# A change to a kernel

A Trainium2 kernel in Tile. Each change is traced through the code before it is run; then its result is given, and at the end why.

## The inputs

From the reference program:

~~~python
D_MODEL = 1024
BATCH = 1
SEQ = 1024
DEPTH = 1
DEC_BATCH = 8
DEC_SEQ = 8
PAST_LEN = 2048
PAGE_SIZE = 128
N_META = 16
D_FF = 2816
DN_DK = 128
DN_DV = 128
DN_HEADS = D_MODEL // DN_DV
DN_CONV = 4
DN_CHUNK = 64
SWA_HD = 128
SWA_HEADS = D_MODEL // SWA_HD
SWA_KV_HEADS = SWA_HEADS // 4
SWA_GROUP = SWA_HEADS // SWA_KV_HEADS
WINDOW = 128
SWA_BLOCK = 128
RMS_EPS = 1e-6
L2_EPS = 1e-6
DN_QK_W = DN_HEADS * DN_DK
DN_V_W = DN_HEADS * DN_DV
DN_CONV_W = 2 * DN_QK_W + DN_V_W
SWA_Q_W = SWA_HEADS * SWA_HD
SWA_KV_W = SWA_KV_HEADS * SWA_HD
IN_SIZES = (DN_CONV_W, DN_V_W, DN_HEADS, DN_HEADS, SWA_Q_W, SWA_KV_W, SWA_KV_W, D_MODEL, D_MODEL)
D_IN = sum(IN_SIZES)
kernel_name = 'hybrid_gdn_swa_macaron_step'
~~~

The reference program's inputs, by name, type and shape:

~~~text
x_prompt: float32 [1, 1024, 1024]
x_sample: float32 [8, 8, 1024]
state_dn_conv: float32 [1, 8, 3, 3072]
state_dn_ssm: float32 [1, 8, 8, 128, 128]
cache_swa_meta_k: float32 [1, 8, 16, 2, 128]
cache_swa_meta_v: float32 [1, 8, 16, 2, 128]
cache_swa_k: float32 [1, 8, 128, 2, 128]
cache_swa_v: float32 [1, 8, 128, 2, 128]
meta_tokens: float32 [16, 1024]
ffn1_norm_pre: float32 [1, 1024]
ffn1_norm_post: float32 [1, 1024]
ffn1_w_gate: float32 [1, 1024, 2816]
ffn1_w_up: float32 [1, 1024, 2816]
ffn1_w_down: float32 [1, 2816, 1024]
mix_norm_pre: float32 [1, 1024]
mix_norm_post: float32 [1, 1024]
w_in: float32 [1, 1024, 7696]
dn_conv_w: float32 [1, 4, 3072]
dn_a_log: float32 [1, 8]
dn_dt_bias: float32 [1, 8]
dn_norm_w: float32 [1, 128]
swa_sinks: float32 [1, 8]
w_out: float32 [1, 1024, 1024]
ffn2_norm_pre: float32 [1, 1024]
ffn2_norm_post: float32 [1, 1024]
ffn2_w_gate: float32 [1, 1024, 2816]
ffn2_w_up: float32 [1, 1024, 2816]
ffn2_w_down: float32 [1, 2816, 1024]
~~~

## The kernel

This version passes the check below. Parts that the changes do not touch are left out, as marked.

~~~python
import itertools
from contextlib import ExitStack, contextmanager
import numpy as np
import concourse.bass as bass
import concourse.tile as tile
from concourse import mybir
F32 = mybir.dt.float32
F32R = mybir.dt.float32r
BF16 = mybir.dt.bfloat16
AF = mybir.ActivationFunctionType
ALU = mybir.AluOpType
AX = mybir.AxisListType
PSUM = bass.MemoryType.PSUM
DRAM = bass.MemoryType.DRAM
P = 128
D = 1024
KD = D // P
DFF = 2816
NF = DFF // P
NTOK = 1104
EPS = 1e-6
TILES = [(t * 128, 128) for t in range(8)] + [(1024, 80)]
CHUNKS = [(0, 512), (512, 256), (768, 336)]
CW = 512
CHUNK_TILES = [(0, 1, 2, 3), (4, 5), (6, 7, 8)]
WHOLE = tuple((i, 0, n) for i, (_, n) in enumerate(CHUNKS))
PIECES = ((0, 0, 256), (0, 256, 256)) + WHOLE[1:]
WHERE = [(i, TILES[t][0] - CHUNKS[i][0]) for i in range(3) for t in CHUNK_TILES[i]]
def f32(ap):
    return ap.bitcast(F32)
class Ctx:
    def __init__(self, tc):
        self.tc, self.nc = tc, tc.nc
        self.n = 0
    def name(self, s):
        self.n += 1
        return f"{s}_{self.n}"
    def pool(self, es, name, bufs=1, space=None, side="left"):
        kw = {"bufs": bufs}
        if space is not DRAM:
            kw["side"] = side
        if space is not None:
            kw["space"] = space
        if space is not DRAM:
            kw["reuse_waits"] = "tile"
        return es.enter_context(self.tc.tile_pool(name=name, **kw))
    def t(self, pool, shape, dt=F32, tag=None, bufs=None):
        kw = {} if bufs is None else {"bufs": bufs}
        return pool.tile(shape, dt, tag=tag, name=self.name(tag), **kw)
def late_load(c, dst, src):
    c.tc.keep_in_program_order(c.nc.sync.dma_start(dst, src))
def bcast_rows(ap, n=P):
    return bass.AP(tensor=ap.tensor, offset=ap.offset, ap=[[0, n]] + [list(x) for x in ap.ap])
def rstd(c, pool, x, n, scale, eps, tag, dump=None):
    nc = c.nc
    r = c.t(pool, [P, 1], tag="r" + tag, bufs=2)
    if dump is None:
        dump = c.t(pool, [P, D], BF16, tag="dump", bufs=1)
    nc.scalar.activation(dump[:n], x[:n], AF.Square, accum_out=r[:n])
    nc.gpsimd.tensor_scalar(out=r[:n], in0=r[:n], scalar1=scale, scalar2=eps, op0=ALU.mult, op1=ALU.add)
    nc.gpsimd.tensor_tensor(out=r[:n], in0=r[:n], in1=c.mhalf[:n, 0:1], op=ALU.pow)
    return r
def normed(c, pool, x, n, g, dump=None):
    r = rstd(c, pool, x, n, 1.0 / D, EPS, "n", dump)
    c.nc.vector.scalar_tensor_tensor(out=x[:n], in0=x[:n], scalar=r[:n, 0:1], in1=g[:n], op0=ALU.mult, op1=ALU.mult)
# ... lines 66 to 71 left out
    ps = c.t(psum, [P, KD, P], tag="tr")
# ... lines 73 to 78 left out
def to_chunk(c, xT, t):
    col = WHERE[t][1]
    def evac(ps):
        n = ps.shape[2]
        for k in range(0, KD, 4):
            hi, lo = (x[:, k:k + 4, col:col + n] for x in xT)
            c.nc.scalar.copy(hi, ps[:, k:k + 4])
            c.nc.vector.tensor_tensor(out=lo, in0=ps[:, k:k + 4], in1=f32(hi), op=ALU.subtract)
    return evac
def mm3_steps(nc, ps, w, x, k_range, first=True, last=True):
    n = len(k_range)
    for i, (wh, wl, xh, xl) in enumerate((*w(k), *x(k)) for k in k_range):
        nc.tensor.matmul(ps, wh, xh, start=first and i == 0, stop=False)
        yield
        nc.tensor.matmul(ps, wh, xl, start=False, stop=False)
        yield
        nc.tensor.matmul(ps, wl, xh, start=False, stop=last and i == n - 1)
        yield
def mm3(*args):
    drain(mm3_steps(*args))
def drain(steps):
    for _ in steps:
        pass
def weave(*streams):
    order = sorted((a + (b - a) * (i + 0.5) / n, j) for j, (g, a, b, n) in enumerate(streams) for i in range(n))
    for _, j in order:
        next(streams[j][0], None)
    for g, *_ in streams:
        drain(g)
def chained(*gens):
    for g in gens:
        yield from g
def steps_of(g, n):
    return itertools.islice(g, n)
def new_chunk(c, pool, i):
    return tuple(c.t(pool, [P, KD, CHUNKS[i][1]], F32R, tag=f"x{x}{i}") for x in "hl")
FAST = ((0, 0), (0, 1), (1, 0))
class Ffn:
    def __init__(self, c, names, I, ntok, h_d, plain):
        self.c, self.nc, self.h_d, self.plain = c, c.nc, h_d, plain
        wg, wu, wd = (I[n] for n in names)
        self.src = {"g": wg, "u": wu, "d": wd}
        self.half = ntok // 2
        self.tail = self.half - 512
        self.parts = ((0, 256), (256, self.half))
        self.rows = [P] * 8 + [2 * self.tail]
        self.X = {p: [None, None] for p in range(1, 8)}
        self.st, self.ready, self.early, self.fin, self.late = {}, {}, {}, {}, iter(())
        self.urgent = {(1, "g")}
    def x_tiles(self, pool, p, parts):
        for i in parts:
            lo, hi = self.parts[i]
            self.X[p][i] = tuple(self.c.t(pool, [P, 4, hi - lo], F32R, tag=f"x{p}{i}{x}") for x in "hl")
    def place(self, psum, p, i, o, src, n):
        c, nc = self.c, self.nc
        ps = c.t(psum, [P, 4, P], tag="tr")
        for k in range(4):
            nc.tensor.transpose(ps[:, k, :n], src[:n, k * P:(k + 1) * P], c.ident[:n, :n])
        hi, lo = (x[:, :, o:o + n] for x in self.X[p][i])
        nc.scalar.copy(hi, ps[:, :, :n])
        nc.vector.tensor_tensor(out=lo, in0=ps[:, :, :n], in1=f32(hi), op=ALU.subtract)
    def where(self, t):
        return (1, 256, self.tail) if t == 8 else (t % 4 // 2, t % 2 * P, P)
    def left(self, psum, x, t):
        i, o, n = self.where(t)
        for p, h in ((1, 0), (2, 512)):
            self.place(psum, p, i, o, x[:, h:h + 512], n)
            yield
    def right(self, pool, psum, x, y, t):
        nc = self.nc
        i, o, n = self.where(t)
        x1, x2, y1, y2 = x[:n, 0:512], x[:n, 512:], y[:n, 0:512], y[:n, 512:]
        s = self.c.t(pool, [P, 512], tag="sum", bufs=2)[:n]
        op = lambda e, out, a, b, o: e.tensor_tensor(out=out, in0=a, in1=b, op=o)
        op(nc.vector, s, y1, y2, ALU.add)
        op(nc.vector, y1, x1, y1, ALU.subtract)
        op(nc.gpsimd, x1, s, x1, ALU.subtract)
        op(nc.gpsimd, x2, x2, x1, ALU.subtract)
        for p, src in ((4, y2), (5, s), (7, y1), (6, x1), (3, x2)):
            self.place(psum, p, i, o, src, n)
            yield
    def raw(self, kind, fs, names):
        b = [{} for _ in fs]
        for name in names:
            r, s = int(name[0]) - 1, int(name[1]) - 1
            if kind == "d":
                r, s = s, r
            for x, f in zip(b, fs):
                x[name] = self.c.t(self.rawp, [P, 512], tag="raw")
                self.nc.sync.dma_start(x[name].rearrange("p (k t) -> p k t", t=P),
                                       self.src[kind][f + s * (NF // 2)][:, 4 * r:4 * r + 4])
        return b
    def difference(self, b, name, x, y):
        if name not in b:
            b[name] = self.c.t(self.tp, [P, 512], tag="T")
            self.nc.vector.tensor_tensor(out=b[name], in0=b[x], in1=b[y], op=ALU.subtract)
        return b[name]
    def w_op(self, b, p, key=None):
        if key in self.ready:
            return self.ready.pop(key)
        c, nc, made = self.c, self.nc, lambda *a: self.difference(b, *a)
        if p == 4:
            s = b["T2"]
            nc.vector.tensor_tensor(out=s, in0=b["21"], in1=s, op=ALU.subtract)
        elif p == 7:
            s = made("T3", "22", "12")
        elif p == 5:
            s = made("T1", "12", "11")
        elif p == 6:
            made("T1", "12", "11")
            s = made("T2", "22", "T1")
        else:
            s = b[{1: "11", 2: "21", 3: "22"}[p]]
        return self.w_split(self.wp, s)
    def w_split(self, pool, s):
        hi, lo = (self.c.t(pool, [P, 512], F32R, tag=f"w{x}") for x in "hl")
        self.nc.scalar.copy(hi, s)
        self.nc.gpsimd.tensor_tensor(out=lo, in0=s, in1=f32(hi), op=ALU.subtract)
        return hi, lo
    def ahead(self, pool, tag):
        for kind in "gu":
            r = f32(self.c.t(pool, [P, KD, P], F32R, tag=tag))
            self.nc.sync.dma_start(r, self.src[kind][0])
            r = r.rearrange("p k t -> p (k t)")
            for p, name in ((1, "11"), (2, "21")):
                b = {name: r[:, 512 * (p - 1):512 * p]}
                self.ready[0, kind, p] = self.w_op(b, p)
    def view(self, ps, parts):
        return ps[:, 256 + self.parts[parts[0]][0]:256 + self.parts[parts[-1]][1]]
    def cols(self, a, parts):
        return a[:, self.parts[parts[0]][0]:self.parts[parts[-1]][1]]
    def product(self, ps, w, p, parts, first):
        for k in range(4):
            for a, b in FAST:
                for i in parts:
                    self.nc.tensor.matmul(self.view(ps, (i,)), w[a][:, k * P:(k + 1) * P], self.X[p][i][b][:, k, :],
                                          start=first and k + a + b == 0, stop=k == 3 and a == 1, skip_group_check=not first)
                yield
    def v(self, tag):
        return self.c.t(self.vp[tag], [P, self.half], tag=tag)
    def gate_up(self, f, kind, prods, b, parts=(0, 1), a_bank="A"):
        c, nc = self.c, self.nc
        st = self.st.setdefault((f, kind), {})
        for p in prods:
            w = self.w_op(b, p, (f, kind, p)) if (p, "w") not in st else st[p, "w"]
            if len(parts) == 1:
                st[p, "w"] = w
            bank = {1: a_bank, 2: a_bank, 6: "B", 7: "B", 4: "B", 5: "C", 3: "C"}[p]
            first = p not in (2, 3)
            if bank == "B" or first and bank not in st:
                st[bank] = self.c.t(self.pb[bank], [P, 1024], tag=bank)
            yield from self.product(st[bank], w, p, parts, first)
            ps, sl = self.view(st[bank], parts), lambda a: self.cols(a, parts)
            if p == 1:
                if "s" not in st:
                    st["s"] = self.v("s" + kind)
                nc.scalar.copy(sl(st["s"]), ps)
            elif p == 2:
                if kind == "g":
                    if f not in self.h11:
                        self.h11[f] = self.v("g11")
                    nc.scalar.activation(sl(self.h11[f]), ps, AF.Silu)
                else:
                    h = sl(self.h11[f])
                    nc.vector.tensor_tensor(out=h, in0=h, in1=ps, op=ALU.mult)
            else:
                out, x = {6: ("u2", "s"), 7: ("s", "u2"), 4: ("s", "s"), 3: ("u2", "u2"), 5: (None, None)}[p]
                if out:
                    if out not in st:
                        st[out] = self.v(out + kind)
                    add = nc.vector.tensor_tensor(out=st[out], in0=st[x], in1=ps, op=ALU.add)
                    if p == 6 and (f, kind) in self.urgent:
                        c.tc.keep_in_program_order(add)
                if p == 7:
                    st["u3"] = self.v("u3" + kind)
                    nc.vector.tensor_tensor(out=st["u3"], in0=st["s"], in1=self.view(st["C"], parts), op=ALU.add)
            if len(parts) == 2 and p != 6:
                next(self.late, None)
    def hidden(self, f):
        c, nc = self.c, self.nc
        g, u = self.st[f, "g"], self.st[f, "u"]
        op = lambda out, x, y, o: nc.vector.tensor_tensor(out=out, in0=x, in1=y, op=o)
        stores = []
        def times(key):
            nc.gpsimd.tensor_tensor(out=g[key], in0=g[key], in1=u[key], op=ALU.mult)
            return g[key]
        def split(p, s):
            hs = c.t(self.hsp, [P, 2, self.half], F32R, tag="hs")
            if f == NF // 2 - 1 and p not in (1, 4):
                nc.vector.tensor_copy(hs[:, 0], s)
            else:
                nc.scalar.copy(hs[:, 0], s)
            op(hs[:, 1], s, f32(hs[:, 0]), ALU.subtract)
            stores.append((self.h_d[f, p - 1].rearrange("p (x t) -> p x t", x=2), f32(hs)))
        def store(queue=nc.sync if f == NF // 2 - 1 else nc.scalar):
            for x in stores:
                queue.dma_start(*x)
            stores.clear()
        h11 = self.h11.pop(f)
        split(1, h11)
        h22 = times("u3")
        yield
        store(nc.scalar)
        split(4, h22)
        h21 = times("s")
        yield
        store(nc.scalar)
        h12 = times("u2")
        if f in self.plain:
            split(8, h21)
            yield
            store()
            split(2, h12)
            yield
            store()
            yield
            return
        s1, s2 = self.v("S1"), self.v("S2")
        op(s1, h21, h22, ALU.add)
        split(5, s1)
        yield
        store()
        op(s2, s1, h11, ALU.subtract)
        split(6, s2)
        yield
        store()
        split(2, h12)
        op(h21, h11, h21, ALU.subtract)
        yield
        store()
        split(7, h21)
        op(s2, h12, s2, ALU.subtract)
        yield
        store()
        split(3, s2)
        yield
        store()
        yield
    def open_sums(self, es, side):
        c = self.c
        one = c.pool(es, "act0", bufs=2, side=side)
        self.vp = {t: one for t in ("sg", "su", "g11")}
        self.h11 = {}
    def open_rest(self, es, side):
        two = self.c.pool(es, "act1", side=side)
        self.vp.update({t: two for t in ("u2g", "u3g", "u2u", "u3u", "S1", "S2")})
        self.hsp = self.c.pool(es, "hs", bufs=4, side=side)
    def start(self, f, split):
        b = self.early.pop(f, None) or {k: {} if (f, k, 1) in self.ready else self.raw(k, (f,), ("11", "21"))[0]
                                        for k in "gu"}
        for parts in ((0,), (1,)) if split else ((0, 1),):
            for p in (1, 2):
                for kind in "gu":
                    yield from self.gate_up(f, kind, (p,), b[kind], parts, "A" if kind == "g" else "C")
        for kind in "gu":
            for key in ("A", "C", (1, "w"), (2, "w")):
                self.st[f, kind].pop(key, None)
    def up(self, started):
        for f in range(NF // 2):
            for kind in "gu":
                b, = self.raw(kind, (f,), ("11", "12", "22", "21"))
                for p in (6, 5, 7, 4, 3) if f < started else (1, 6, 5, 7, 2, 4, 3):
                    drain(self.gate_up(f, kind, (p,), b))
                    if kind == "g" and p in (7, 4, 3):
                        key = {7: "u3", 4: "s", 3: "u2"}[p]
                        st = self.st[f, kind]
                        self.nc.scalar.activation(st[key], st[key], AF.Silu)
                    if kind == "u" and p == 7 and f < started or p == 2 and kind == "u":
                        drain(self.late)
                        self.late = self.hidden(f)
                        next(self.late)
    def values(self, hbp, group, p):
        hb = [self.c.t(hbp, [P, 2, self.half], F32R, tag="hb") for _ in group]
        for x, f in zip(hb, group):
            self.nc.sync.dma_start(f32(x), self.h_d[f, p - 1].rearrange("p (x t) -> p x t", x=2))
        return hb
    def turns(self, ds, items, parts):
        ps = {}
        for d in ds:
            self.psy.append(self.psy.pop(0))
            ps[d] = self.c.t(self.psy[-1], [P, 1024], tag="y")
        for j, (w, hb) in enumerate(items):
            for d in ds:
                for x, y in FAST:
                    for i in parts:
                        lo, hi = self.parts[i]
                        self.nc.tensor.matmul(self.view(ps[d], (i,)), w[x][:, d * P:(d + 1) * P], hb[:, y, lo:hi],
                                              start=j + x + y == 0, stop=j == len(items) - 1 and x == 1)
        for d in ds:
            yield d, self.view(ps[d], parts)
    def down(self, groups, accp, hbp):
        c, nc = self.c, self.nc
        acc = self.acc = {p: c.t(q, [P, 4, self.half], tag=f"acc{p}") for q, ps in accp for p in ps}
        dve = lambda out, x, y: nc.vector.tensor_tensor(out=out, in0=x, in1=y, op=ALU.add)
        pool = lambda out, x, y: nc.gpsimd.tensor_tensor(out=out, in0=x, in1=y, op=ALU.add)
        part = lambda p, d, parts: self.cols(acc[p][:, d], parts)
        both = (0, 1)
        for vi, group in enumerate(groups[:-1]):
            got, ahead = {}, iter(())
            if vi == 0:
                runs = (1, 2, 3, 6, 5, 7, 4)
# ... lines 380 to 409 left out
        def beside(n):
            for op, p, q in adds[n]:
                for d in range(4):
                    op(part(p, d, both), part(p, d, both), part(q, d, both))
        def block(q, column, hb, ds, parts):
            items = [(x, y) for row, h in zip("12", hb) for x, y in zip(w[row + column], h)]
            for d, v in self.turns(ds, items, parts):
                dve(part(q, d, parts), part(q, d, parts), v)
                yield
# ... lines 419 to 425 left out
        for i in range(2):
            for q, column in ((4, "1"), (5, "2")):
                for ds in ((0, 1), (2,), (3,)) if i == 0 and q == 4 else ((0,), (1,), (2,), (3,)):
                    yield from block(q, column, second, ds, (i,))
    def end(self, psum, pool, t, finish):
# ... lines 431 to 436 left out
        ps = c.t(psum, [P, KD, P], tag="tr")
        for d in range(KD):
            q = ((2, 3) if t < 4 else (4, 5))[d // 4]
            src = tl[:, d // 2, d % 2] if t == 8 else a[q][:, d % 4, t % 4 * P:t % 4 * P + P]
            nc.tensor.transpose(ps[:n, d, :], src, c.ident)
        self.fin[t] = finish(t, n, ps.rearrange("p k t -> p (k t)"), pool, psum)
        next(self.fin[t])
    def spare(self, pool, t):
        if t % 4 < 2:
            return self.c.t(pool, [P, D], tag="y")
        return self.acc[1].rearrange("p d t -> p (d t)")[:, t % 4 * D - 2 * D:t % 4 * D - D]
    def left_over(self, t, own):
        if t < 4 or t == 8:
            return own
        return self.acc[2 if t < 6 else 3].rearrange("p d t -> p (d t)")[:, t % 2 * D:t % 2 * D + D]
    def tail_steps(self, psum, pool, finish, what):
        for t in what:
            if t is None:
                pass
            elif isinstance(t, tuple):
                next(self.fin[t[0]], None)
            else:
                self.end(psum, pool, t, finish)
            yield
def post_add(c, pool, y, n, g, res, dump):
    nc = c.nc
    r = rstd(c, pool, y, n, 1.0 / D, EPS, "p", dump)
    nc.vector.scalar_tensor_tensor(out=y[:n], in0=y[:n], scalar=r[:n, 0:1], in1=g[:n], op0=ALU.mult, op1=ALU.mult)
    nc.gpsimd.tensor_tensor(out=y[:n], in0=y[:n], in1=res[:n], op=ALU.add)
def post_norm(c, pool, src, y, n, g, res):
    r = rstd(c, pool, src, n, 4.0 / D, 4.0 * EPS, "p")
    c.nc.vector.tensor_tensor(out=y[:n], in0=src[:n], in1=g[:n], op=ALU.mult)
    c.nc.vector.scalar_tensor_tensor(out=y[:n], in0=y[:n], scalar=r[:n, 0:1], in1=res[:n], op0=ALU.mult, op1=ALU.add)
# ... lines 470 to 484 left out
def load_x(c, dst, t, I):
    if t < 8:
        late_load(c, dst, I["x_prompt"][0, t * P:(t + 1) * P, :])
    else:
        late_load(c, dst[0:64], I["x_sample"].rearrange("b s d -> (b s) d"))
        late_load(c, dst[64:80], I["meta_tokens"])
def ba_weights(c, pool, I):
    raw = c.t(pool, [P, KD, 16], tag="baraw", bufs=1)
    late_load(c, raw, I["w_ba"])
    w = c.t(pool, [P, KD, 32], F32R, tag="ba", bufs=1)
    c.nc.scalar.copy(w[:, :, 0:16], raw)
    c.nc.gpsimd.tensor_tensor(out=w[:, :, 16:32], in0=raw, in1=f32(w[:, :, 0:16]), op=ALU.subtract)
    return w
NEG = -1e30
PADW = 1131
S0C, M0C = 1027, 1115
H = 8
C_IDENT, C_TRI, C_TRI8, C_BLK8, C_TRIQ, C_MNEG, C_MNEG8 = (i * P for i in range(7))
C_SMASK = 7 * P
C_BASE = C_SMASK + 8
C_BASE0 = C_BASE + 272
C_SBIAS = C_BASE0 + 144
C_W = C_SBIAS + 304
# ... lines 508 to 510 left out
    live = (r < 80)
    same = (seq[:, None] == seq[None, :]) & live[:, None] & live[None, :]
# ... lines 513 to 539 left out
class Mixer:
    def __init__(self, c, xT, I, O, es, ba_w):
        self.c, self.nc, self.xT, self.I, self.O, self.ba_w = c, c.nc, xT, I, O, ba_w
# ... lines 543 to 547 left out
        self.wp = c.pool(es, "mw", bufs=2, side="right")
        self.ek = ExitStack()
        self.pcp, self.pcs = c.pool(self.ek, "mpc", side="right"), 3
        t = lambda shape, tag, dt=F32: c.t(kp, shape, dt, tag=tag)
# ... lines 552 to 580 left out
    def key_constants(self, es):
        c, nc, I = self.c, self.nc, self.I
        kc = c.pool(es, "keysc", side="right")
        t = lambda shape, tag, dt=F32: c.t(kc, shape, dt, tag=tag)
        self.cst = t([P, C_SMASK - P], "cst")
        nc.sync.dma_start(self.cst, I["cst"][:, P:C_SMASK])
        self.ones = t([P, P], "ones")
        nc.gpsimd.memset(self.ones, 1.0)
    def k(self, col, w=P, n=P):
        c_ident = self.c.ident
        return c_ident[:n, :w] if col == C_IDENT else self.cst[:n, col - P:col - P + w]
    def ps(self, shape, tag, bufs=1):
        return self.c.t(self.psgu if tag == "gu" else self.psum, shape, tag=tag, bufs=None if tag == "gu" else bufs)
    def w_in(self, col, queue=None):
        c, nc = self.c, self.nc
        raw = c.t(self.wraw, [P, KD, P], tag="raw")
        (queue or nc.sync).dma_start(raw, self.I["w_in"][col])
        hi = c.t(self.wp, [P, KD, P], F32R, tag="wh")
        lo = c.t(self.wp, [P, KD, P], F32R, tag="wl")
        nc.scalar.copy(hi, raw)
        nc.gpsimd.tensor_tensor(out=lo, in0=raw, in1=f32(hi), op=ALU.subtract)
        return hi, lo
    def proj(self, *args, **kw):
        drain(self.proj_steps(*args, **kw))
    def proj_steps(self, col, evac, ntok=NTOK, order=WHOLE):
        w = self.ready.pop(col, None) or self.w_in(col)
        for piece in order:
            yield from self.proj_piece(w, piece, evac, ntok)
    def proj_piece(self, w, piece, evac, ntok):
        i, o, n = piece
        c0 = CHUNKS[i][0] + o
        n = min(n, ntok - c0)
        ps = self.ps([P, 512], "gu")
        yield from mm3_steps(self.nc, ps[:, :n], lambda k: (w[0][:, k], w[1][:, k]),
                             lambda k: tuple(x[:, k, o:o + n] for x in self.xT[i]), range(KD))
        evac(i, c0, n, ps)
    def ba_steps(self):
        nc, w = self.nc, self.ba_w
        for i, o, n in PIECES:
            c0 = CHUNKS[i][0] + o
            ps = self.ps([P, 512], "gu")
            for k in range(KD):
                for x in range(2):
                    nc.tensor.matmul(ps[:32, :n], w[:, k], self.xT[i][x][:, k, o:o + n], start=k + x == 0,
                                     stop=k + x == KD)
                    yield
            nc.scalar.copy(self.ba[:32, c0:c0 + n], ps[:32, :n])
    def before(self, rest):
        self.x = [{} for _ in range(H)]
        self.ba = self.c.t(self.pcp, [P, PADW + 3], tag="pc", bufs=3)
        self.ready = {8 + h: self.w_in(8 + h, self.nc.scalar) for h in range(2)}
        first = self.ba_steps(), self.keys_conv(0, PIECES), self.keys_conv(1, PIECES)
        for streams in rest:
            weave((chained(*(steps_of(g, m) for g, m in zip(first, (16, 24, 24)))), 0, 1, 64), *streams)
        self.first = first
    def gates(self, tp):
        c, nc, I, ba, kp = self.c, self.nc, self.I, self.ba, self.kp
# ... lines 638 to 711 left out
    def conv_steps(self, j, pool, tag, bufs, out, order=WHOLE):
# ... lines 713 to 717 left out
        def evac(i, c0, n, ps):
            if i < 2:
                nc.scalar.copy(pc[:, 3 + c0:3 + c0 + n], ps[:, :n])
            else:
                e = 1024 - c0
                nc.scalar.copy(pc[:, 3 + c0:3 + 1024], ps[:, 0:e])
                nc.scalar.copy(pc[:, 0:3], ps[:, e + 77:e + 80])
                nc.scalar.copy(sv[:, :, 3:11], ps[:, e:e + 64].rearrange("p (s w) -> p s w", w=8))
                nc.scalar.copy(pc[:, M0C + 3:M0C + 19], ps[:, e + 64:e + 80])
        yield from self.proj_steps(j, evac, order=order)
        pool = pool()
        st = c.t(pool, [P, 27], tag="cst", bufs=2)
        nc.gpsimd.tensor_copy(st[:, 0:24].rearrange("p (s w) -> p s w", w=3), sv[:, :, 8:11])
        nc.gpsimd.tensor_copy(st[:, 24:27], pc[:, 1024:1027])
        nc.sync.dma_start(self.O["conv"][:, j, :], st)
        cv = c.t(pool, [P, PADW], tag=tag, bufs=bufs)
        nc.gpsimd.tensor_scalar(out=cv, in0=pc[:, 0:PADW], scalar1=self.cw[:, j, 0:1], scalar2=0.0,
# ... lines 735 to 742 left out
    def pack8(self, dst, cv, meta=True):
        nc = self.nc
        nc.gpsimd.tensor_copy(dst[:, 0:64].rearrange("p (s w) -> p s w", w=8),
                              cv[:, S0C:S0C + 88].rearrange("p (s w) -> p s w", w=11)[:, :, 0:8])
        if meta:
            nc.gpsimd.tensor_copy(dst[:, 64:80], cv[:, M0C:M0C + 16])
    def keys_conv(self, h, order=WHOLE):
        return self.conv_steps(8 + h, lambda: self.kpool, "cv", 4, self.x[h], order)
    def sums(self, h):
        dt = self.x[h]["dt"] = self.c.t(self.kpool, [P, 9, P], tag="dt", bufs=3)
        self.nc.sync.dma_start(dt.rearrange("p t k -> p (t k)"), bcast_rows(self.gc_d[h].rearrange("t k -> (t k)")))
    def decays(self, h):
        nc, dt = self.nc, self.x[h]["dt"]
        nc.gpsimd.tensor_tensor(out=dt[:, 0:8, :], in0=dt[:, 0:8, :],
                                in1=self.k(C_MNEG).unsqueeze(1).to_broadcast([P, 8, P]), op=ALU.add)
        nc.gpsimd.tensor_tensor(out=dt[:80, 8, :80], in0=dt[:80, 8, :80], in1=self.k(C_MNEG8, 80, 80), op=ALU.add)
        for t in range(9):
            m = P if t < 8 else 80
            nc.scalar.activation(dt[:m, t, :m], dt[:m, t, :m], AF.Exp, bias=self.ngc[:m, t, h:h + 1])
        yield
    def keys(self, h):
# ... lines 764 to 815 left out
        for t0 in (0, 4, 8):
            products(t0)
            if t0 == 8:
                for store in ((self.dt_d[h][:, 0:8, :], dt[:, 0:8, :]), (self.dt_d[h][0:80, 8, 0:80], dt[0:80, 8, 0:80])):
                    c.tc.keep_in_program_order(nc.sync.dma_start(*store))
                for half in range(2):
                    r = slice(half * 64, half * 64 + 64)
# ... lines 823 to 825 left out
    def all_keys(self):
        c = self.c
        with ExitStack() as ek:
            self.psum = c.pool(ek, "pskeys", space=PSUM)
            self.key_constants(ek)
            self.kpool = self.qep = c.pool(ek, "keys", side="right")
            with ExitStack() as eg:
                gates = self.gates(c.pool(eg, "gt", side="right"))
                drain(self.first[0])
# ... lines 835 to 851 left out
    def lane_solve(self, a, n, size, tmp):
        nc = self.nc
        def step(j):
            w = size - 1 - j
            t = tmp[:n, 0:j * w].rearrange("p (r c) -> p r c", c=w)
            nc.vector.tensor_tensor(out=t, in0=a[:n, 0:j, j:j + 1].to_broadcast([n, j, w]),
                                    in1=a[:n, j:j + 1, j + 1:size].to_broadcast([n, j, w]), op=ALU.mult)
            nc.vector.tensor_tensor(out=a[:n, 0:j, j + 1:size], in0=a[:n, 0:j, j + 1:size], in1=t, op=ALU.add)
        return [lambda j=j: step(j) for j in range(1, size - 1)]
    def solve_steps(self, pool):
# ... lines 862 to 865 left out
        def load8():
            nc.gpsimd.memset(a8, 0.0)
            for s in range(8):
                blk = self.b8_d[8 * s:8 * s + 8, :, 8 * s:8 * s + 8]
                nc.sync.dma_start(a8[8 * s:8 * s + 8, 0:8, 0:8], blk.rearrange("r h c -> h r c"))
            nc.sync.dma_start(a8[64:72], self.b8_d[64:80, :, 64:80].rearrange("r h c -> h r c"))
        def store8():
            nc.gpsimd.memset(a8.rearrange("p r c -> p (r c)")[:, 0:256:17], 1.0)
            nc.sync.dma_start(self.l8_d.rearrange("s h r c -> (s h) r c"), a8)
        def load():
            nc.sync.dma_start(a.rearrange("p r c -> p (r c)"), self.la_d.rearrange("h t f r c -> (h t f) (r c)"))
        def store():
            nc.gpsimd.memset(a.rearrange("p r c -> p (r c)")[:, 0:4096:65], 1.0)
            nc.sync.dma_start(self.lr_d.rearrange("h t f r c -> (h t f) (r c)"), a.rearrange("p r c -> p (r c)"))
            out = self.lrt_d.rearrange("h t f r c -> (h t f) r c")
            for q in range(4):
                at = tmp.rearrange("p (r c) -> p r c", c=64)
                nc.scalar.copy(at, a[:, :, 16 * q:16 * q + 16].rearrange("p r c -> p c r"))
                nc.sync.dma_start(out[:, 16 * q:16 * q + 16, :], at)
        return ([load8] + self.lane_solve(a8, 72, 16, tmp) + [store8, load]
                + self.lane_solve(a, P, 64, tmp) + [store])
    def swa_kv(self, pool, tmp):
        c, nc, O, I = self.c, self.nc, self.O, self.I
# ... lines 889 to 896 left out
        def tokens(kind, g, fm):
            gs = slice(g * P, (g + 1) * P)
            if kind == 0:
                for cols, k in ((slice(16, 144), fm[:, 0:1024].rearrange("p (t k) -> p t k", k=P)),
                                (slice(0, 16), fm[:, 1088:NTOK].unsqueeze(1).to_broadcast([P, 8, 16]))):
                    hi, lo = (x[:, g, :, cols] for x in self.kx)
                    nc.scalar.copy(hi, k)
                    nc.gpsimd.tensor_tensor(out=lo, in0=k, in1=f32(hi), op=ALU.subtract)
                nc.gpsimd.tensor_copy(self.kn[:, g, :], fm[:, 1024:1088])
                pt = self.ps([P, 4, P], "pt", 2)
# ... lines 907 to 911 left out
            else:
                for t0 in (0, 4, 8):
# ... lines 914 to 917 left out
                    if t0 < 8:
                        hi, lo = (v[:, t0:t0 + n, gs] for v in self.vt)
                        nc.scalar.copy(hi, pt)
                        nc.vector.tensor_tensor(out=lo, in0=pt, in1=f32(hi), op=ALU.subtract)
                    if t0:
                        nc.scalar.copy(vt[:m, t0 // 8, gs], pt[:m, n - 1, :])
                    yield
        before = iter(())
        for kind, g in ((0, 0), (0, 1), (1, 0), (1, 1)):
            fm = c.t(tmp, [P, NTOK], tag="fm", bufs=2)
# ... lines 928 to 932 left out
        for new, tail, meta, win, cache in ((ktok[:, 1], ktok[:, 0], O["p_meta_k"], O["p_win_k"], "k"),
# ... lines 934 to 936 left out
            sw = O["s_win_" + cache][0]
            c.tc.keep_in_program_order(nc.sync.dma_start(sw[:, 0:120], self.I["cache_swa_" + cache][0][:, 8:P]))
            for s in range(8):
                nc.sync.dma_start(gd(sw[s, 120:P]), new[8 * s:8 * s + 8])
# ... lines 941 to 944 left out
        nc.vector.tensor_copy(self.vm, vm)
        nc.vector.tensor_tensor(out=self.vm[32:48], in0=vm[32:48], in1=f32(self.vm[32:48]), op=ALU.subtract)
    def swa_q(self, h):
        c, nc = self.c, self.nc
        def evac_q(i, c0, n, ps):
            q = c.t(self.qep, [P, CW], tag="qe", bufs=2)
            nc.scalar.activation(q[:, :n], ps[:, :n], AF.Copy, scale=P ** -0.5)
            nc.sync.dma_start(self.q_d[h][:, c0:c0 + n], q[:, :n])
        def evac_g(i, c0, n, ps):
            q = c.t(self.qep, [P, CW], tag="qe", bufs=2)
            nc.scalar.activation(q[:, :n], ps[:, :n], AF.Tanh, scale=0.5)
            nc.gpsimd.tensor_scalar(out=q[:, :n], in0=q[:, :n], scalar1=0.5, scalar2=0.5, op0=ALU.mult, op1=ALU.add)
            nc.sync.dma_start(self.sg_d[h][:, c0:c0 + n], q[:, :n])
        return self.proj_steps(32 + h, evac_q, ntok=1088), self.proj_steps(52 + h, evac_g, ntok=1088)
# ... lines 959 to 973 left out
    def swa_block(self, t, p, pool):
# ... lines 975 to 981 left out
        nc.scalar.copy(qh, q)
        nc.gpsimd.tensor_tensor(out=ql, in0=q, in1=f32(qh), op=ALU.subtract)
        kx = [x[:, g].rearrange("p t k -> p (t k)")[:, slice(k0, k0 + 272)] for x in self.kx]
        w = 144 * (t + 1) - k0
# ... lines 986 to 998 left out
        nc.gpsimd.tensor_copy(m3[:, :, 0:3:2], meta.unsqueeze(2).to_broadcast([P, 2, 2, 16]))
        nc.gpsimd.tensor_tensor(out=m3[:, :, 1], in0=meta, in1=f32(m3[:, :, 0]), op=ALU.subtract)
        yield
        sg = c.t(pool, [P, 2, P], tag="sgb", bufs=2)
# ... lines 1003 to 1008 left out
        nc.scalar.copy(pm, pt[:48, 0:2])
        ops, late = [(self.vm[:, gs], pm)], []
        yield
        parts = [(own, t, "pto")]
        if t:
            parts.append((0, t - 1, "ptp"))
        for k1, tk, tag in parts:
# ... lines 1016 to 1019 left out
            nc.scalar.copy(ph, pt[:, 0:2])
            nc.vector.tensor_tensor(out=pl, in0=pt[:, 0:2], in1=f32(ph), op=ALU.subtract)
            vh, vl = (v[:, tk, gs] for v in self.vt)
            ops += [(vh, ph), (vl, ph)]
            late.append((vh, pl))
            yield
        if not t:
            yield
        po = self.ps([P, 4, P], "po")
        for k, (v, p_) in enumerate(ops + late):
            nc.tensor.matmul(po[:, 0:2], v, p_, start=k == 0, stop=k == len(ops + late) - 1)
        nc.vector.tensor_tensor(out=sg, in0=sg, in1=po[:, 0:2], op=ALU.mult)
        nc.sync.dma_start(self.yw_d[hs, :, cols].rearrange("h p t -> p h t"), sg)
        yield
    def swa_blocks(self, pool):
        bl = [self.swa_block(t, p, pool) for p in range(4) for t in range(8)]
        part = lambda i, n: steps_of(bl[i], n) if 0 <= i < len(bl) else iter([None] * n)
        for i in range(len(bl) + 3):
            yield from part(i, 1)
            yield from part(i - 3, 1)
            yield from part(i - 2, 3)
    def swa_sample(self, g, pool, tmp):
        c, nc, I = self.c, self.nc, self.I
# ... lines 1043 to 1093 left out
    def window(self, pool, es):
        c = self.c
        self.hd, self.qep = {}, pool
        el = ExitStack()
        solve = iter(self.solve_steps(c.pool(el, "lanes", side="right")))
        n_solve = 14 + 62 + 4
        def solving(g, n, every):
            for i, _ in enumerate(g):
                if i % every == 0:
                    next(solve, lambda: None)()
                yield
        with ExitStack() as et:
            tmp = c.pool(et, "swat")
            kv = self.swa_kv(pool, tmp)
            left = next(kv)
            weave((solving(self.q1, 0, 6), 0, 1, 72), (left, 0.15, 0.95, 3))
            drain(kv)
        ss = [ExitStack(), ExitStack()]
        blocks = self.swa_blocks(pool)
        for p in range(4):
# ... lines 1114 to 1124 left out
            weave((fill, 0, 0.85 if p == 3 else 1, 146 if p == 3 else 289), (steps_of(blocks, 40 if p < 3 else 55), 0, 1, 40 if p < 3 else 55),
                  *side)
            for st in solve if p == 2 else ():
                st()
            if p > 1:
                ss[p - 2].close()
    def z_gate(self, h, pool, done=None):
        c, nc = self.c, self.nc
        Z = self.hd[h]["Z"] = c.t(pool, [P, 1088], tag="Z")
        def evac(first):
            def f(i, c0, n, ps):
                th = c.t(pool, [P, CW], tag="tz", bufs=2)
                nc.scalar.activation(th[:, :n], ps[:, :n], AF.Tanh, scale=0.5)
                nc.vector.scalar_tensor_tensor(out=Z[:, c0:c0 + n], in0=th[:, :n], scalar=1.0,
                                               in1=ps[:, :n] if first else Z[:, c0:c0 + n], op0=ALU.add, op1=ALU.mult)
            return f
# ... lines 1141 to 1149 left out
    def qv_steps(self, h, pool):
        x = self.hd[h] = {}
        yield from self.conv_steps(h, lambda: self.hq, "qv", 2, x)
        yield from self.conv_steps(16 + h, lambda: self.hq, "cv", 1, x)
    def solves8(self, pool):
        c, nc = self.c, self.nc
        self.r8 = c.t(pool, [80, H, 80], tag="r8")
        nc.gpsimd.memset(self.r8, 0.0)
        for s in range(8):
            r = slice(8 * s, 8 * s + 8)
            nc.sync.dma_start(self.r8[r, :, r], self.l8_d[s, :, 0:8, 0:8].rearrange("h r c -> r h c"))
        nc.sync.dma_start(self.r8[64:80, :, 64:80], self.l8_d[8].rearrange("h r c -> r h c"))
    def persistent(self, pool):
        c, nc = self.c, self.nc
        self.ms = [c.t(pool, [P, 8, P], tag=f"ms{i}") for i in range(1)]
        self.p8 = [c.t(pool, [64, P], tag=f"p8{i}") for i in range(2)]
        for m in self.ms + self.p8:
            nc.gpsimd.memset(m, 0.0)
    def prep(self, h, g, pool):
        c, nc = self.c, self.nc
        T = lambda shape, tag, bufs=None, dt=F32: c.t(pool, shape, dt, tag=tag, bufs=bufs)
# ... lines 1171 to 1173 left out
        R = x["R", g] = T([P, 4, P], f"R{g}")
# ... lines 1175 to 1217 left out
    def squares(self, h, cq, tiles, pool):
        c, nc = self.c, self.nc
        sq = c.t(pool, [P, P], tag="sqp")
        pt = self.ps([P, 4, P], "tr")
        for i, q in enumerate(tiles):
            nc.tensor.transpose(pt[:, i, :], q, self.k(C_IDENT))
        for i in range(len(tiles)):
            nc.scalar.activation(sq, pt[:, i, :], AF.Square, accum_out=cq[:, i:i + 1])
        nc.vector.tensor_scalar(out=cq, in0=cq, scalar1=P * EPS, scalar2=4 * EPS * P * EPS, op0=ALU.mult, op1=ALU.add)
    def prep8(self, h, pool):
        c, nc, I = self.c, self.nc, self.I
        T = lambda shape, tag, bufs=None, dt=F32: c.t(pool, shape, dt, tag=tag, bufs=bufs)
# ... lines 1230 to 1259 left out
    def chain(self, h, pool):
        c, nc = self.c, self.nc
        T = lambda shape, tag, bufs=None, dt=F32: c.t(pool, shape, dt, tag=tag, bufs=bufs)
# ... lines 1263 to 1266 left out
        def normed(o, rows, t, i, on):
            sq = T([P, P], "sq", 2)
            cq = x["cq8"] if t == 8 else x["cq", t // 4][:, t % 4:t % 4 + 1]
            nc.scalar.activation(sq[rows], o[rows], AF.Square, accum_out=so[rows, t:t + 1])
            f = T([P, 1], "f", 2)
            nc.vector.scalar_tensor_tensor(out=f[rows], in0=so[rows, t:t + 1], scalar=1.0 / P, in1=cq[rows],
                                           op0=ALU.mult, op1=ALU.add)
            nc.gpsimd.tensor_tensor(out=f[rows], in0=f[rows], in1=c.mhalf[rows, 0:1], op=ALU.pow)
            nc.scalar.activation(on[rows, i, :], o[rows], AF.Copy, scale=f[rows, 0:1])
# ... lines 1276 to 1288 left out
        S = T([P, P], "S", 3)
# ... lines 1290 to 1296 left out
        on = T([P, 1, P], "on8")
# ... lines 1298 to 1304 left out
        for t in range(8):
# ... lines 1306 to 1329 left out
            S = S2
# ... lines 1331 to 1340 left out
                pu = self.ps([P, 4, P], "on")
# ... lines 1342 to 1348 left out
    def emit(self, h, pool):
        nc = self.nc
        x = self.hd[h]
        Z = x["Z"]
        for on, t0, n, w in x["on"]:
            pt = self.ps([P, 4, P], "on")
# ... lines 1355 to 1366 left out
    def heads(self, pool, mg):
        def early(h):
            yield from self.prep8(h, pool)
            yield from self.prep(h, 0, pool)
        def early0():
            prep = self.prep(0, 0, pool)
            yield from steps_of(prep, 1)
            yield from steps_of(prep8, 1)
            self.solves8(pool)
            yield from prep
            yield from prep8
# ... lines 1378 to 1380 left out
        for h in range(H):
# ... lines 1382 to 1384 left out
            if h < H - 1:
                if h:
                    streams += [(self.qv_steps(h + 1, pool), 0, 0.5, 145), (self.z_gate(h, pool), 0.5, 1, 145)]
                else:
                    streams += [(self.qv_steps(1, pool), 0, 0.55, 145), (z0, 0.55, 1, 73)]
                streams += [(early(h + 1), 0.75 if h else 0.8, 1, 8)]
            else:
                out = self.emit(h, pool)
# ... lines 1393 to 1398 left out
    def run(self, mg, es):
        c = self.c
        self.all_keys()
        self.ek.close()
        with ExitStack() as e:
            self.psum = c.pool(e, "psswa", space=PSUM)
            self.window(c.pool(e, "swa"), es)
        with ExitStack() as e:
            self.psum = c.pool(e, "psheads", space=PSUM)
            pool = c.pool(e, "heads", side="right")
            self.persistent(pool)
            self.heads(pool, mg)
class Merge:
    def __init__(self, c, m, I, h1_d, h2_d, gain, xp, es):
        self.c, self.nc, self.m, self.I, self.h1_d, self.h2_d, self.gain = c, c.nc, m, I, h1_d, h2_d, gain
        self.xp, self.es = xp, es
        self.tr, self.w = {}, {}
    def load_w(self, i):
# ... lines 1417 to 1420 left out
        for j, k in enumerate(ks):
# ... lines 1422 to 1424 left out
            for q in range(2):
                cols = slice(q * D // 2, (q + 1) * D // 2)
                nc.scalar.copy(wh[:, cols], raw[:, cols])
                nc.gpsimd.tensor_tensor(out=wl[:, cols], in0=raw[:, cols], in1=f32(wh[:, cols]), op=ALU.subtract)
            self.w[k] = wh, wl
    def pair(self, yh, yl):
        self.nc.scalar.copy(yh[:, :, :64], f32(yl)[:, :, :64])
        self.nc.vector.tensor_tensor(out=yh[:, :, 64:], in0=f32(yl)[:, :, :64], in1=f32(yh)[:, :, :64], op=ALU.subtract)
    def pair_mm(self, ps, yh, half):
        hs = slice(half * 512, half * 512 + 512)
        for k in range(KD):
            for x in range(2):
                self.nc.tensor.matmul(ps, yh[:, k, :], self.w[k][x][:, hs], start=k + x == 0, stop=k + x == KD)
                yield
    def split(self, yh, yl, ks, n, pin=lambda op: op):
        pin(self.nc.scalar.copy(yh[:, ks, :n], f32(yl)[:, ks, :n]))
        pin(self.nc.vector.tensor_tensor(out=yl[:, ks, :n], in0=f32(yl)[:, ks, :n], in1=f32(yh)[:, ks, :n],
                                         op=ALU.subtract))
    def mm(self, ps, yh, yl, half, n, ks, first=True, last=True):
        hs = slice(half * 512, half * 512 + 512)
        return mm3_steps(self.nc, ps[:n], lambda k: (yh[:, k, :n], yl[:, k, :n]),
                         lambda k: (self.w[k][0][:, hs], self.w[k][1][:, hs]), ks, first, last)
    def begin(self):
# ... lines 1448 to 1452 left out
        nc.sync.dma_start(f32(yl)[:, ks, :], self.m.y_d[0][ks, :, 0:P].rearrange("h p t -> p h t"))
        self.split(yh, yl, ks, P, c.tc.keep_in_program_order)
        yield
        self.ps0 = [self.m.ps([P, 512], "gu") for _ in range(2)]
# ... lines 1457 to 1460 left out
    def begin_last(self, y):
        c, nc = self.c, self.nc
        yh, yl = self.y0
        nc.scalar.copy(yh[:, H - 1], y)
        nc.vector.tensor_tensor(out=yl[:, H - 1], in0=y, in1=f32(yh)[:, H - 1], op=ALU.subtract)
        yield
        for half in range(2):
            drain(self.mm(self.ps0[half], yh, yl, half, P, range(H - 1, H), False, True))
        self.o0 = f32(c.t(self.first, [P, H, P], F32R, tag="yh")).rearrange("p h t -> p (h t)")
        for half in range(2):
            nc.scalar.copy(self.o0[:, half * 512:half * 512 + 512], self.ps0[half])
        yield
    def finish(self, t, n, o, dump):
        c, nc, pool = self.c, self.nc, self.pool
        t0 = TILES[t][0]
        res = c.t(pool, [P, D], tag="res")
        nc.sync.dma_start(res[:n], self.h1_d[t0:t0 + n])
        post_add(c, pool, o, n, self.gain("mix_norm_post", pool), res, dump)
        nc.sync.dma_start(self.h2_d[t0:t0 + n], o[:n])
        normed(c, pool, o, n, self.gain("ffn2_norm_pre", pool), res)
        self.o[t] = o
        if t in (2, 8):
            self.kept[t] = c.t(self.f2_d, [P, D], tag="kept", bufs=2)
            nc.sync.dma_start(self.kept[t][:n], o[:n])
    def feed(self, t):
        if t in (4, 5):
            return self.f2.right(self.pool, self.f2.ptr, self.o[t - 4], self.o[t], t), 5
        return self.f2.left(self.f2.ptr, self.o[t], t), 2
    def rest(self):
        pool, right = self.pool, self.f2.right
        x2, x8, y8 = (f32(self.c.t(pool, [P, H, P], F32R, tag=tag)).rearrange("p h t -> p (h t)")
                      for tag in ("yl", "yl", "yh"))
        n = self.f2.tail
        for x, src in ((x2, self.kept[2]), (x8[:n], self.kept[8][:n]), (y8[:n], self.kept[8][n:2 * n])):
            self.nc.sync.dma_start(x, src)
        yield from right(pool, self.f2.ptr, x2, self.o[6], 6)
        yield from self.feed(3)[0]
        yield from right(pool, self.f2.ptr, x8, y8, 8)
        yield from right(pool, self.f2.ptr, self.o[3], self.o[7], 7)
    def load(self, t):
        c, nc, pool = self.c, self.nc, self.pool
        n = min(TILES[t][1], 1088 - TILES[t][0])
        yl = c.t(pool, [P, H, P], F32R, tag="yl")
        y = self.m.y_d[t - t % 4]
        nc.sync.dma_start(f32(yl)[:, :, :n], y[:, :, t % 4 * P:t % 4 * P + n].rearrange("h p t -> p h t"))
        yh = c.t(pool, [P, H, P], F32R, tag="yh")
        if n == 64:
            self.pair(yh, yl)
        else:
            self.split(yh, yl, slice(0, H), n)
        return yh, yl, n
    def tile_(self, t, yh, yl, n, o):
# ... lines 1513 to 1526 left out
    def run(self, f2, es):
# ... lines 1528 to 1530 left out
        self.f2_d = c.pool(es, "keptd", space=DRAM)
        pso = ExitStack()
        self.psum = c.pool(pso, "pso", space=PSUM, side="right")
        order = (0, 4, 1, 5, 2, 8, 6, 3, 7)
        y = self.load(order[1])
        self.finish(0, P, self.o0, c.t(self.pool, [P, H, P], F32R, tag="yh").rearrange("p h t -> p (h t)"))
        for i in range(1, 9):
# ... lines 1538 to 1540 left out
            done = []
            if i > 1 and order[i - 2] != 6:
                g, n = self.feed(order[i - 2])
                done = [(g, 0.6, 0.95, n)]
# ... lines 1545 to 1547 left out
def body(tc, I, O):
    nc = tc.nc
    with ExitStack() as es:
# ... lines 1551 to 1553 left out
        dp = c.pool(es, "scratch", space=DRAM)
        ex, em, ew, e1 = ExitStack(), ExitStack(), ExitStack(), ExitStack()
        c.ident = c.t(cp, [P, P], tag="ident")
        nc.scalar.dma_start(c.ident, I["cst"][:, C_IDENT:C_IDENT + P])
# ... lines 1558 to 1562 left out
        def gain(name, pool):
            if name not in gains:
                gains[name] = c.t(pool, [P, D], tag="g_" + name, bufs=1)
                late_load(c, gains[name], bcast_rows(I[name][0]))
            return gains[name]
        h1_d = c.t(dp, [NTOK, D], tag="h1_d")
        h2_d = c.t(dp, [1088, D], tag="h2_d")
        GROUPS = ((0, 1), (2, 3, 4), (5, 6), (7, 8), (9, 10))
        f1 = Ffn(c, ("ffn1_w_gate", "ffn1_w_up", "ffn1_w_down"), I, NTOK,
                 c.t(dp, [NF // 2, 8, P, NTOK], tag="hid1"), GROUPS[-1])
        f2 = Ffn(c, ("ffn2_w_gate", "ffn2_w_up", "ffn2_w_down"), I, 1088,
                 c.t(dp, [NF // 2, 8, P, 1088], tag="hid2"), GROUPS[-1])
        ea, ea1, eb, ep = ExitStack(), ExitStack(), ExitStack(), ExitStack()
        for p in (3, 4, 2, 7, 5, 6, 1):
            f1.x_tiles(c.pool(ea, f"xs{p}", side="right"), p, (0, 1))
        f1.wp = c.pool(ea, "w", bufs=5)
        f1.open_sums(ea, "left")
        f1.pb = dict.fromkeys("AC", c.pool(ea, "pac", space=PSUM))
# ... lines 1581 to 1587 left out
            def load(t):
                x = xs[t] = c.t(xin, [P, D], tag=f"x{t}" if t in order[:5] else "x", bufs=1 if t in order[:5] else 2)
                if abs(t) < 8:
                    nc.sync.dma_start(x, I["x_prompt"][0, t * P:(t + 1) * P, :])
                elif t < 0:
                    nc.sync.dma_start(x[:h], flat[:h])
                else:
                    nc.sync.dma_start(x[:64 - h], flat[h:])
                    nc.sync.dma_start(x[64 - h:h], I["meta_tokens"])
                if t == 0:
                    gain("ffn1_norm_pre", xin)
            def norm(t):
                normed(c, xin, xs[t], h if abs(t) == 8 else P, gains["ffn1_norm_pre"])
# ... lines 1601 to 1641 left out
        def finish1(t, n, ps, pool, psum):
            res = c.t(pool, [P, D], tag="res")
            load_x(c, res, t, I)
            y = f1.spare(pool, t)
            post_norm(c, pool, ps, y, n, gain("ffn1_norm_post", pool), res)
            t0 = TILES[t][0]
            nc.sync.dma_start(h1_d[t0:t0 + n], y[:n])
            yield from pre_norm(c, pool, psum, y, f1.left_over(t, res), n, gain("mix_norm_pre", pool),
                                to_chunk(c, uT[WHERE[t][0]], t))
# ... lines 1651 to 1686 left out
        f2.pb = dict.fromkeys("AC", c.pool(ea, "pac", space=PSUM))
# ... lines 1688 to 1734 left out
def lay_out(inp):
# ... lines 1736 to 1751 left out
    a["sink_rows"] = np.ascontiguousarray(np.tile(np.repeat(a["swa_sinks"][0].reshape(2, 4), 8, axis=1), (1, 4)).T)
# ... lines 1753 to 1755 left out
_OUTS = {
# ... lines 1757 to 1761 left out
def kernel(**inputs):
# ... lines 1763 to 1766 left out
    I = {k: nc.dram_tensor(f"in_{k}_dram", a.shape, mybir.dt.from_np(a.dtype), kind="ExternalInput").ap()
         for k, a in arrays.items()}
    O = {k: nc.dram_tensor(f"out_{k}_dram", s, F32, kind="ExternalOutput").ap() for k, s in _OUTS.items()}
# ... lines 1770 to 1779 left out
~~~

## The check

Each version is built for the chip and then run in the instruction-level simulator with its race detector on. The run must end, and the outputs must be finite and agree with the reference within bounds. A version can fail by a data race, a semaphore race, a deadlock, NaN or inf, wrong values, a read of memory that it has not written, or a refusal by the build. The simulator fills memory that was never written with NaN and refuses most reads of bytes that still belong to an earlier tile. Tile gives a tile its slot at its first write; tiles of one tag take their slots in the order in which the code first writes them, while other ready work may be reordered; a deadlock over slots is found when the kernel is built.

## Change 1, to the kernel above

~~~diff
--- before.py
+++ after.py
@@ -124,7 +124,6 @@
         self.rows = [P] * 8 + [2 * self.tail]
         self.X = {p: [None, None] for p in range(1, 8)}
         self.st, self.ready, self.early, self.fin, self.late = {}, {}, {}, {}, iter(())
-        self.urgent = {(1, "g")}
     def x_tiles(self, pool, p, parts):
         for i in parts:
             lo, hi = self.parts[i]
@@ -217,7 +216,7 @@
     def v(self, tag):
         return self.c.t(self.vp[tag], [P, self.half], tag=tag)
     def gate_up(self, f, kind, prods, b, parts=(0, 1), a_bank="A"):
-        c, nc = self.c, self.nc
+        nc = self.nc
         st = self.st.setdefault((f, kind), {})
         for p in prods:
             w = self.w_op(b, p, (f, kind, p)) if (p, "w") not in st else st[p, "w"]
@@ -246,9 +245,7 @@
                 if out:
                     if out not in st:
                         st[out] = self.v(out + kind)
-                    add = nc.vector.tensor_tensor(out=st[out], in0=st[x], in1=ps, op=ALU.add)
-                    if p == 6 and (f, kind) in self.urgent:
-                        c.tc.keep_in_program_order(add)
+                    nc.vector.tensor_tensor(out=st[out], in0=st[x], in1=ps, op=ALU.add)
                 if p == 7:
                     st["u3"] = self.v("u3" + kind)
                     nc.vector.tensor_tensor(out=st["u3"], in0=st["s"], in1=self.view(st["C"], parts), op=ALU.add)
@@ -295,22 +292,22 @@
             return
         s1, s2 = self.v("S1"), self.v("S2")
         op(s1, h21, h22, ALU.add)
+        op(s2, s1, h11, ALU.subtract)
         split(5, s1)
-        yield
-        store()
-        op(s2, s1, h11, ALU.subtract)
-        split(6, s2)
         yield
         store()
         split(2, h12)
+        op(s1, h12, s2, ALU.subtract)
+        yield
+        store()
+        split(6, s2)
+        yield
+        store()
         op(h21, h11, h21, ALU.subtract)
+        split(7, h21)
         yield
         store()
-        split(7, h21)
-        op(s2, h12, s2, ALU.subtract)
-        yield
-        store()
-        split(3, s2)
+        split(3, s1)
         yield
         store()
         yield
~~~

### Trace

1. Hunks in order.
 - `__init__` loses `self.urgent`.
 - `gate_up` binds only `nc`, dropping `c`.
 - The `u2`/`s` add loses its handle and the `keep_in_program_order` call for `(1, "g")`, p == 6. This touches tag `u2g` and PSUM bank B.
 - `hidden` moves `op(s2, s1, h11)` ahead of `split(5, s1)` and moves `split(2, h12)` ahead of split 6. It writes h12 - s2 into `s1` instead of `s2`, moves `op(h21, ...)` beside split 7, and makes split 3 read `s1`. Tags are S1, S2, u2g, sg, g11 and hs.

2. Names. Does `gate_up` still use the dropped `c`? The printed uses are `self.c.t(self.pb[bank], ...)` and `self.v(...)`, and neither needs the local. The only printed read of `urgent` was the removed test. Parts of `body` are left out, and nothing printed there reads that name.

3. Values, old against new, for a non-plain f such as 0.
 - Old: s1 = h21 + h22; s2 = s1 - h11; h21 = h11 - h21; s2 = h12 - s2.
 - New: s1 and the first s2 are identical, then `op(s1, h12, s2, ALU.subtract)` gives h12 - s2 in s1.
 - Stored products: 5 gets the old s1, 6 gets s2 unchanged, 2 gets h12, 7 gets h11 - h21, 3 gets h12 - s2. All five agree with the old ones.
 - `stores` pairs each `hs` with `self.h_d[f, p - 1]`, so a new order changes no address.

4. Can the new overwrite of `s1` damage product 5? `split(5, s1)` has a ScalarE copy and a VectorE subtract reading s1, both traced before the overwrite. Tile records write-after-read on the tile's accesses and emits the semaphore between ScalarE and VectorE. Likewise s2 is read by split 6 after the new op, and both only read it. The overwrite of `h21` follows `op(s1, h21, h22)`, its only earlier reader in this branch. `op(s2, s1, h11)` is a VectorE read of a VectorE result, a same-engine dependency that needs a wait on this engine; Tile tracks it as RAW.

5. Yields in the tail: after 5, 2, 6, 7, 3, and one final; six, as before. With the two leading ones that is eight, so `next(self.late, None)` paces the same and `drain(self.late)` ends it. Each `store()` follows the yield after its split, and the list is cleared.

6. Slots of S1. `act1` has one buffer per tag, and S1 now lives until split 3. Does the next S1 write meet a cycle? S1 of f+1 is written in `hidden(f+1)`, which is created only after `drain(self.late)` has emitted every instruction of `hidden(f)`. All the old tile's readers are therefore earlier in code order, and none needs the new tile. S2's last reader is now split 6, which is also earlier.

7. Tag `u2g`, also one buffer, is the sharper case. Its last readers are `split(2, h12)` and `op(s1, h12, s2)`.
 - For f = 0, if started, `hidden` begins after u's p = 7. p = 4 gives step 2, and p = 3 gives step 3 (`h12`, s1, s2, split 5).
 - For f = 1, if started, g's p = 6 comes first and does not advance `late`, so its add on a new `u2g` is traced before split 2. Does the add wait for ever? p = 5 uses bank C, and its `next` now emits both last readers; neither depends on p = 6 or on f = 1's `u2g`. Before the change they came after p = 7 at the earliest, and the reader of s2 came one step later still.
 - If f = 1 is not started, p = 1 advances first and both readers precede p = 6.
 - For a middle f such as 5, `hidden` starts at u's p = 2; p = 4 and p = 3 give steps 2 and 3, and p = 1 of f = 6 emits the readers before p = 6.

8. Does the removed pin carry a needed wait? The add's inputs `st[x]` and `ps` are tracked by RAW and its output by slot release. The pin restricts scheduling only; the scheduler may issue ready readers of the old `u2g` ahead of the blocked add. The exact rules of that call are not printed.

9. Tag hs: four buffers, claim order 1, 4, 5, 2, 6, 7, 3. Each tile is freed by its own store DMA, whose input is that tile alone. A fifth claim waits for the store of split 1, already traced. No loop forms.

10. Last trips: f = 9 and 10 are in `GROUPS[-1]`, so they return through the `self.plain` branch, which is unchanged. f = 8's `hidden` is drained before f = 9's begins. Shapes and engines are the same fp32 `[P, half]` VectorE operands in SBUF; no tile is added.

11. Weighing: the algebra is preserved, and s1's reuse is ordered by tracked dependencies. The riskiest access is the overwrite of `s1`, closed by `split(5, s1)` being traced before it. The residual doubt is a slot deadlock around `u2g` with the pin gone, yet the new order emits its readers earlier. The forecast is a pass.

Verdict before the run: it passes the check (chance of passing: 84 in 100).

### Result

The version passed the check.

## Why change 1 passed

A near version deadlocked:

~~~text
DeadlockException: Deadlock detected!
Tile u2g_201_1165 (needed by I-1166, InstTensorTensor from kernel.py::248) is waiting for a slot of tag 'u2g' of pool 'act1' (bufs=1); all of that tag's slots are held by u2g_150_813.
Tile raw_284_1752 (needed by I-1753, InstDMACopy from kernel.py::167) is waiting for a slot of tag 'raw' of pool 'raw' (bufs=8); all of that tag's slots are held by raw_221_1316, raw_247_1496, raw_248_1498, raw_249_1500, raw_250_1502, raw_281_1746, raw_282_1748, raw_283_1750.
Tile B_214_1246 (needed by I-1247, InstMatmult from kernel.py::213) is waiting for a slot of tag 'B' of pool 'pb' (bufs=2); all of that tag's slots are held by B_200_1140, B_209_1207.
[cut]
~~~

From that version to this one (the hunks that bear on the fault; 2 others are left out):

~~~diff
--- before.py
+++ after.py
@@ -246,13 +246,10 @@
                     if out not in st:
                         st[out] = self.v(out + kind)
-                    add = nc.vector.tensor_tensor(out=st[out], in0=st[x], in1=ps, op=ALU.add)
-                    if p == 6:
-                        self.sixth = add.ins
+                    nc.vector.tensor_tensor(out=st[out], in0=st[x], in1=ps, op=ALU.add)
                 if p == 7:
                     st["u3"] = self.v("u3" + kind)
                     nc.vector.tensor_tensor(out=st["u3"], in0=st["s"], in1=self.view(st["C"], parts), op=ALU.add)
             if len(parts) == 2 and p != 6:
-                with self.c.tc.issue_after(self.sixth) if p == 5 and (f, kind) == self.begun else nullcontext():
-                    next(self.late, None)
+                next(self.late, None)
     def hidden(self, f):
         c, nc = self.c, self.nc
@@ -296,20 +293,20 @@
         s1, s2 = self.v("S1"), self.v("S2")
         op(s1, h21, h22, ALU.add)
+        op(s2, s1, h11, ALU.subtract)
         split(5, s1)
-        yield
-        store()
-        op(s2, s1, h11, ALU.subtract)
-        split(6, s2)
         yield
         store()
         split(2, h12)
+        op(s1, h12, s2, ALU.subtract)
+        yield
+        store()
+        split(6, s2)
+        yield
+        store()
         op(h21, h11, h21, ALU.subtract)
+        split(7, h21)
         yield
         store()
-        split(7, h21)
-        op(s2, h12, s2, ALU.subtract)
-        yield
-        store()
-        split(3, s2)
+        split(3, s1)
         yield
         store()
@@ -335,5 +332,4 @@
                 self.st[f, kind].pop(key, None)
     def up(self, started):
-        self.begun = started - 1, "g"
         for f in range(NF // 2):
             for kind in "gu":
~~~

The easiest place to break is tag `u2g` of pool `act1`, which has one buffer. At p == 6 of the next f, the add needs that slot while the previous f's `u2g`, read as `h12`, may still have readers to run. They are `split(2, h12)` and `op(s1, h12, s2, ALU.subtract)`. In a started f they are traced one advance later, at p == 5, by a bare `next(self.late, None)`. Nothing orders them after the add, so the scheduler can run them first and free the slot.

The near version wrapped that call in `issue_after(self.sixth)` for `(f, kind) == self.begun`, set by `started - 1, "g"`. By the language rules this puts the block's instructions on the add's engine behind it. There the block held `op(s2, s1, h11, ALU.subtract)`. The old `u2g` is freed only after `op(s2, h12, s2, ALU.subtract)`, which needs that s2; the add waits for the slot.

The message agrees: `u2g_201_1165`, needed by an InstTensorTensor, waits while `u2g_150_813` holds the slot. That the add is the p == 6 one is likely, since p == 6 first writes `u2g`. The `raw` and `B` waits likely follow. With the new order but the wrapper kept, both readers' VectorE operations would be held directly (not run).

On a chip. No chip run of this version is shown, and a pass in the simulator leaves that open.

The trace in hindsight. The forecast was right. Step 7 decided it: it put the p == 6 add before the last readers of the old `u2g`, and found that neither depends on the add. Recounted: the tail has six yields, eight with the two leading ones; in the old order `split(2, h12)` came at p == 7 and `op(s2, h12, s2)` at p == 4. Step 7 rests on the value of `started`, which is not printed, and branches on it. Step 8 guesses at what `keep_in_program_order` does and says its rules are not printed. The pass settles the doubt of step 11: no deadlock with the pin gone. It does not show whether the earlier readers were needed for that.

To carry over. When a change orders interleaved work after an instruction that waits for a slot of a one-buffer tag, check whether that work contains, or feeds, the last readers of the tile holding the slot. If it does, the build deadlocks, and with no such edge the readers may run first.
